# Expert 0's early load of unit 11 into a spare buffer, with re-paced PE idle turns and Pool work, and regrouped output-store semaphores

A Trainium2 kernel in raw Bass, reviewed for correctness before it was run.

## The reference

~~~python
import jax, jax.numpy as jnp
from jax import lax
import numpy as np
D_MODEL = 1024
BATCH = 1
SEQ = 1024
DEPTH = 1
DEC_BATCH = 1
DEC_SEQ = 256
PAST_LEN = 128
D_MIX = D_MODEL
D_CONV = D_MIX // 2
D_FOURIER = D_MIX - D_CONV
CONV_HEADS = 8
FOURIER_GROUPS = 8
FOURIER_GROUP_DIM = D_FOURIER // FOURIER_GROUPS
CONV_WIDTH = 3
CONV_PAD = (CONV_WIDTH - 1) // 2
D_IN = 3 * D_CONV + D_FOURIER
N_EXPERTS = 16
CAPACITY_FACTOR = 2
D_FF = 2816
EPS = 1e-6
kernel_name = "hybrid_conv_fourier_ec_encoder"
def rmsnorm(x, g):
    xf = x.astype(jnp.float32)
    var = jnp.mean(xf * xf, axis=-1, keepdims=True)
    return (xf * lax.rsqrt(var + EPS) * g.astype(jnp.float32)).astype(x.dtype)
def short_conv_mixer(u_b, u_c, u_x, conv_w):
    v = u_c * u_x
    s = v.shape[1]
    vp = jnp.pad(v, ((0, 0), (CONV_PAD, CONV_PAD), (0, 0)))
    y = conv_w[0] * vp[:, 0:s]
    for k in range(1, CONV_WIDTH):
        y = y + conv_w[k] * vp[:, k:k + s]
    return u_b * y
def fourier_mixer(u):
    bn, s, _ = u.shape
    ug = u.reshape(bn, s, FOURIER_GROUPS, FOURIER_GROUP_DIM).astype(jnp.float32)
    f = jnp.fft.fft2(ug, axes=(1, 3), norm="ortho")
    return jnp.real(f).reshape(bn, s, D_FOURIER).astype(u.dtype)
def expert_choice_moe(h, w_router, w_gate, w_up, w_down):
    bn, s, d = h.shape
    t = bn * s
    xt = h.reshape(t, d)
    logits = jnp.einsum("td,de->te", xt.astype(jnp.float32), w_router.astype(jnp.float32))
    aff = jax.nn.softmax(logits, axis=-1)
    cap = CAPACITY_FACTOR * t // N_EXPERTS
    gates, idx = lax.top_k(aff.T, cap)
    xe = jnp.take(xt, idx, axis=0)
    a = jnp.einsum("ecd,edf->ecf", xe, w_gate)
    b = jnp.einsum("ecd,edf->ecf", xe, w_up)
    ye = jnp.einsum("ecf,efd->ecd", jax.nn.silu(a) * b, w_down)
    ye = ye * gates[..., None].astype(ye.dtype)
    out = jnp.zeros_like(xt).at[idx.reshape(-1)].add(ye.reshape(-1, d))
    return out.reshape(bn, s, d)
def encoder_trunk(x, norm_mix, w_in, conv_w, g_conv, g_fourier, w_out,
                  norm_ffn, w_router, w_gate, w_up, w_down, norm_final):
    for l in range(DEPTH):
        h = rmsnorm(x, norm_mix[l])
        u = jnp.einsum("bsd,de->bse", h, w_in[l])
        u_b, u_c, u_x, u_f = jnp.split(u, [D_CONV, 2 * D_CONV, 3 * D_CONV], axis=-1)
        y_conv = rmsnorm(short_conv_mixer(u_b, u_c, u_x, conv_w[l]), g_conv[l])
        y_four = rmsnorm(fourier_mixer(u_f), g_fourier[l])
        y_mix = jnp.concatenate([y_conv, y_four], axis=-1)
        x = x + jnp.einsum("bse,ed->bsd", y_mix, w_out[l])
        x = x + expert_choice_moe(rmsnorm(x, norm_ffn[l]), w_router[l],
                                  w_gate[l], w_up[l], w_down[l])
    return rmsnorm(x, norm_final)
def setup_inputs(seed: int = 0) -> dict:
    key = jax.random.key(seed)
    ks = jax.random.split(key, 16)
    f32 = jnp.float32
    nrm = lambda k, shape, scale: jax.random.normal(k, shape, f32) * scale
    gain = lambda k, shape: 1.0 + 0.02 * jax.random.normal(k, shape, f32)
    return {
        "x_prompt": jax.random.normal(ks[0], (BATCH, SEQ, D_MODEL), f32),
        "x_sample": jax.random.normal(ks[1], (DEC_BATCH, DEC_SEQ, D_MODEL), f32),
        "norm_mix": gain(ks[2], (DEPTH, D_MODEL)),
        "w_in": nrm(ks[3], (DEPTH, D_MODEL, D_IN), D_MODEL ** -0.5),
        "conv_w": nrm(ks[4], (DEPTH, CONV_WIDTH, D_CONV), CONV_WIDTH ** -0.5),
        "g_conv": gain(ks[5], (DEPTH, D_CONV)),
        "g_fourier": gain(ks[6], (DEPTH, D_FOURIER)),
        "w_out": nrm(ks[7], (DEPTH, D_MIX, D_MODEL), D_MIX ** -0.5),
        "norm_ffn": gain(ks[8], (DEPTH, D_MODEL)),
        "w_router": nrm(ks[9], (DEPTH, D_MODEL, N_EXPERTS), D_MODEL ** -0.5),
        "w_gate": nrm(ks[10], (DEPTH, N_EXPERTS, D_MODEL, D_FF), D_MODEL ** -0.5),
        "w_up": nrm(ks[11], (DEPTH, N_EXPERTS, D_MODEL, D_FF), D_MODEL ** -0.5),
        "w_down": nrm(ks[12], (DEPTH, N_EXPERTS, D_FF, D_MODEL), D_FF ** -0.5),
        "norm_final": gain(ks[13], (D_MODEL,)),
    }
def reference(x_prompt, x_sample, norm_mix, w_in, conv_w, g_conv, g_fourier, w_out,
              norm_ffn, w_router, w_gate, w_up, w_down, norm_final):
    y_prompt = encoder_trunk(x_prompt, norm_mix, w_in, conv_w, g_conv, g_fourier, w_out,
                             norm_ffn, w_router, w_gate, w_up, w_down, norm_final)
    y_sample = encoder_trunk(x_sample, norm_mix, w_in, conv_w, g_conv, g_fourier, w_out,
                             norm_ffn, w_router, w_gate, w_up, w_down, norm_final)
    return (y_prompt, y_sample)
_drawn_inputs = setup_inputs
def setup_inputs(seed=0):
    import zlib
    import numpy as np
    out = dict(_drawn_inputs(seed))
    spreads = {}
    factors = {'g_conv': 4.461, 'g_fourier': 4.509, 'norm_ffn': 5.091, 'norm_final': 2.739}
    for name, (base, spread) in spreads.items():
        noise = np.random.default_rng([zlib.crc32(name.encode()), seed]).standard_normal(out[name].shape)
        drawn = base * np.exp(spread * noise) if base else spread * noise
        out[name] = __import__('jax').numpy.asarray(drawn.astype(out[name].dtype))
    for name, factor in factors.items():
        out[name] = (out[name] * factor).astype(out[name].dtype)
    return out
~~~

## The kernel before

This version passed the check below.

Parts that the change does not touch are left out, as marked.

~~~python
from contextlib import ExitStack
import concourse.bass as bass
import numpy as np
from concourse import mybir
F32 = mybir.dt.float32
F32R = mybir.dt.float32r
U32 = mybir.dt.uint32
ALU = mybir.AluOpType
ACT = mybir.ActivationFunctionType
AX_X = mybir.AxisListType.X
P = 128
D = 1024
SEQ, DEC = 1024, 256
T = SEQ + DEC
TILES = T // P
DH = D // 2
GROUP = 64
KD = D // P
JH = DH // P
E = 16
F = 2816
FB = F // P
HID = 4 * P
NC = F // HID + 1
INS = 4 * NC - 2
CAP, CAPS = 2 * SEQ // E, 2 * DEC // E
C = CAP + CAPS
UNITS = INS + FB // 2
FW = 2 * P
KH = KD // 2
LASTS = [1 + 4 * c for c in range(NC)]
BATCH = ((0, 1), (2, 3), (4, 5))
NB = len(BATCH)
DOWNS = (INS + 6, UNITS - 1)
ENDS = [LASTS[b[-1]] for b in BATCH] + list(DOWNS)
LAST_ENDS = ENDS[:NB] + [INS + 4, UNITS - 1]
TURNS = [min(n for n in range(len(ENDS)) if ENDS[n] > LASTS[c]) for c in range(NC)]
SAMPLE = NC + len(DOWNS)
UNIT = 2 * D
QS = P // CAPS
DQ = D // QS
RAW = 11
SPL = 3
EPS = 1e-6
HE = SEQ // 4 + 2
HO = SEQ // 4
SE = DEC // 4 + 2
SO = DEC // 4
LARGE = 2 * HE + 2 * HO
SMALL = 2 * SE + 2 * SO
HB = SEQ // 2 // P
AB_T = T
HALF = SEQ // 2
FX = 7
ROWS_STOP = {1: (0, 1, 2)}
ROWS_UNIT = {INS + 1: (3,), INS + 2: (4,), INS + 3: (5,), INS + 6: (6,), INS + 7: (7, 8), INS + 8: (9,)}
GROUPS = ((0, 4), (4, 8), (8, TILES))
HOME = (0, 1, 2, 0, 1, 2, 3, 4, 5, 6)
EARLY = 3
PROJ = 4 * JH
PT = SEQ // P
SBLK = 3 * JH
RING = 3
ENDS0 = [RAW - 2] + ENDS[1:]
PIECES = TILES // 2
def slot_of(i):
    return (i + RAW - EARLY) % RAW
def build(nc, x, norm_mix, w_in, conv_w, g_conv, g_fourier, w_out, norm_ffn, w_router, w_gate, w_up, w_down,
          norm_final, dft_d, dft_s, out):
    acc = nc.dram_tensor("acc_dram", (T, D), F32).ap()
    xn_d = nc.dram_tensor("xn_dram", (T, D), F32).ap()
# ... lines 72 to 83 left out
    with ExitStack() as ctx:
# ... lines 85 to 87 left out
        def sem(name):
            return ctx.enter_context(nc.semaphore(name))
        KB = 1024
# ... lines 91 to 105 left out
        VW = SEQ + 2
# ... lines 107 to 151 left out
        vals = at("vals", 157 * KB, [E, CAP])
        idxf = at("idxf", 157 * KB + 512, [E, CAP])
        A2 = at("A2", 100 * KB, [E, DEC])
        v2 = at("v2", 101 * KB, [E, CAPS])
        i2 = at("i2", 101 * KB + 128, [E, CAPS], U32)
        i2f = at("i2f", 101 * KB + 256, [E, CAPS])
        svals = at("svals", 102 * KB, [E, CAP])
        qidxf = at("qidxf", 103 * KB, [E, CAP])
        raw = at("raw", 117 * KB, [P, RAW, UNIT])
        spl_h = at("spl_h", 0, [P, SPL, UNIT], F32R)
        spl_l = at("spl_l", 24 * KB, [P, SPL, UNIT], F32R)
        GB = 2 * P
        g = at("g", 48 * KB, [P, FB * GB], F32R)
        gs = at("gs", 72 * KB, [P, FB, CAPS])
        xT = at("xT", 76 * KB, [P, 2, KD, P], F32R)
        xTs = at("xTs", 84 * KB, [P, KD, CAPS])
        xg = at("xg", 86 * KB, [P, D])
        xgs = at("xgs", 90 * KB, [P, DQ])
        yP = at("yP", 94 * KB, [P, D])
# ... lines 171 to 174 left out
        pvs = at("pvs", 75 * KB, [P, 2, P])
        fx = [at(f"fx{n}", o * KB, [P, D]) for n, o in enumerate((86, 90, 94, 86, 90, 94, 181, 185, 189, 193))]
        gfinq = at("gfinq", 98 * KB, [P, DQ])
        accP = at("accP", 99 * KB, [P, D])
# ... lines 179 to 209 left out
        ps = ctx.enter_context(nc.psum_tensor("ps", [P, 8, 512], F32))
# ... lines 211 to 354 left out
        def gate_bank(c):
            if c == 0:
                return bank(3)[:, FW:2 * FW]
            return bank((1, 5)[c % 2])
        def turned(c):
            return bank((3, 7)[c % 2])[:, 0:blocks(c) * P].rearrange("p (b n) -> p b n", b=blocks(c))
        def turned_s(b):
            return bank(3 if b == NB - 1 else 6)
        def batch_blocks(b):
            first = first_block(BATCH[b][0])
            return first, sum(blocks(c) for c in BATCH[b])
        def three(eng, o, a_h, a_l, b_h, b_l, first, last):
            eng.matmul(o, a_h, b_h, start=first, stop=False, skip_group_check=True)
            eng.matmul(o, a_h, b_l, start=False, stop=False, skip_group_check=True)
            return eng.matmul(o, a_l, b_h, start=False, stop=last, skip_group_check=True)
        block = ctx.enter_context(nc.Block())
        @block.sync
        def _(sp):
            def load_win(n):
                if n < JH:
                    col = 3 * DH + n * P
                else:
                    j, q = divmod(n - JH, 3)
                    col = (1, 2, 0)[q] * DH + j * P
                sp.dma_start(win_raw[:, n % 2, :, :], win_v[:, :, col:col + P]).then_inc(win_in[n % 2], 16)
            for t in range(2):
                sp.dma_start(xt[:, t, :], x_t[t]).then_inc(raw_in[t], 16)
            sp.dma_start(gmix[:, :], norm_mix[0].rearrange("(k p) -> p k", p=P), allow_slow_non_contiguous=True).then_inc(gmix_in, 16)
            load_win(0)
            for t in range(2, 5):
                sp.dma_start(xt[:, t, :], x_t[t]).then_inc(raw_in[t], 16)
            load_win(1)
            for t in range(5, TILES):
                sp.dma_start(xt[:, t, :], x_t[t]).then_inc(raw_in[t], 16)
            sp.dma_start(gm2[:, 0:JH], g_conv[0].rearrange("(k p) -> p k", p=P), allow_slow_non_contiguous=True).then_inc(const_in, 16)
            sp.dma_start(gm2[:, JH:KD], g_fourier[0].rearrange("(k p) -> p k", p=P), allow_slow_non_contiguous=True).then_inc(const_in, 16)
            for i in range(3):
                sp.dma_start(cw[:, i, :], conv_w[0, i].rearrange("(k p) -> p k", p=P), allow_slow_non_contiguous=True).then_inc(const_in, 16)
            for n in range(2, PROJ):
                sp.wait_ge(winl_ok, n - 1)
                load_win(n)
                if n == 12:
# ... lines 397 to 403 left out
            sp.wait_ge(u_done, PROJ - 1)
            sp.wait_ge(winl_ok, PROJ)
            for k in range(JH):
                if k == 2:
# ... lines 408 to 410 left out
                    sp.wait_ge(u_done, PROJ + 1)
                sp.dma_start(wof_raw[k][:, :], wout_v[JH + k]).then_inc(wof_in[k // 2], 16)
            def load_unit(e, i):
                if i < INS:
                    c = chunk_of(i)
                    w, kn = blocks(c) * P, KD // blocks(c)
                    fs = slice(first_block(c) * P, first_block(c) * P + w)
                    r = i - first_unit(c)
                    ks = slice(r * kn, (r + 1) * kn)
                    dst = raw[:, slot_of(i), :].rearrange("p (k f) -> p k f", k=kn)
                    sp.dma_start(dst[:, :, 0:w], up_v[e, :, ks, fs]).then_inc(raw_in[slot_of(i)], 16)
                    sp.dma_start(dst[:, :, w:2 * w], gate_v[e, :, ks, fs]).then_inc(raw_in[slot_of(i)], 16)
                else:
                    j = i - INS
                    src = down_v[e, :, 2 * j:2 * j + 2, :]
                    dst = raw[:, slot_of(i), :].rearrange("p (b d) -> p b d", b=2)
                    sp.dma_start(dst, src).then_inc(raw_in[slot_of(i)], 16)
            sp.wait_ge(u_done, PROJ + 1)
            sp.dma_start(gffn[:, :], norm_ffn.partition_broadcast(P)[:, 0, :]).then_inc(gffn_in, 16)
# ... lines 430 to 435 left out
            with nc.Fori(0, TILES // 2 - 1, engines=(sp.engine,), hint_back_edge=True) as tb:
                for s in range(2):
                    sp.wait_ge(x2_ok, tb * 2 + s + 2)
                    sp.dma_start(acc_t[tb * 2 + s], xr[s][:, :]).then_inc(acc_out[s], 16)
                    sp.wait_ge(xn_ok, tb * 2 + s + 3)
                    sp.dma_start(xn_t[tb * 2 + s], xn[:, s, :]).then_inc(xn_out[s], 16)
                    sp.wait_ge(acc_out[s], tb * 16 + 32)
                    sp.dma_start(xr[s][:, :], x_t[tb * 2 + s + 2]).then_inc(r_in[s], 16)
            for m in range(RING, SBLK):
# ... lines 445 to 458 left out
            sp.wait_ge(x2_ok, PT + 2)
            sp.dma_start(acc_t[PT], xr[0][:, :]).then_inc(acc_out[0], 16)
            sp.wait_ge(x1_ok, TILES + 1)
            sp.wait_ge(oc_done, PT + 2)
            load_unit(0, 8)
            load_unit(0, 9)
            load_unit(0, 10)
            sp.wait_ge(xn_ok, PT + 3)
            sp.dma_start(xn_t[PT], xn[:, 0, :]).then_inc(xn_out[0], 16)
            sp.wait_ge(x2_ok, PT + 3)
            sp.dma_start(acc_t[PT + 1], xr[1][:, :]).then_inc(acc_out[1], 16)
            sp.wait_ge(xn_ok, PT + 4)
            sp.dma_start(xn_t[PT + 1], xn[:, 1, :]).then_inc(xn_out[1], 16)
            def released(i):
                if i < INS:
                    return chunk_of(i) + 1
                return NC + min(n for n in range(len(DOWNS)) if DOWNS[n] >= i) + 1
            for i in range(RAW, UNITS):
                sp.wait_ge(pe_s, released(i - RAW))
                load_unit(0, i)
            with nc.Fori(1, E, engines=(sp.engine,), hint_back_edge=True) as e:
                for i in range(UNITS):
                    if i < RAW:
                        sp.wait_ge(pe_s, e * SAMPLE + (released(i - RAW + UNITS) - SAMPLE))
                    else:
                        sp.wait_ge(pe_s, e * SAMPLE + released(i - RAW))
                    load_unit(e, i)
            for s in range(4):
                sp.wait_ge(f_out[s], 16 * sum(min(h, 3) == s for h in HOME))
            sp.wait_ge(z_out, 32)
        @block.gpsimd
        def _(pool):
            for s, n in ((of_done, 2), (x1_ok, 1), (x2_ok, 1), (xn_ok, 2), (nT_ps, 2),
                         (acc_out[0], 16), (acc_out[1], 16), (xn_out[0], 16), (xn_out[1], 16),
                         (yS_ok, 1)):
                pool.sem_inc(s, n)
            pool.memset(ident[:, :], 0.0).then_inc(ident_ok, 1)
            pool.memset(ones[:, :], 1.0).then_inc(ident_ok, 1)
# ... lines 497 to 500 left out
            sv_ = dft_s.rearrange("h p n -> p h n")
            pool.wait_ge(xs_ok, 7)
            pool.dma_start(dd[:, :, :], dft_d.rearrange("p (h n) -> p h n", h=2)).then_inc(dd_in, 16)
            pool.dma_start(tab_h[:, :, :].rearrange("p b n -> p (b n)"), sv_[:, 0, 0:HB * LARGE]).then_inc(tab_in, 16)
            pool.dma_start(tab_l[:, :, :].rearrange("p b n -> p (b n)"), sv_[:, 1, 0:HB * LARGE]).then_inc(tab_in, 16)
            pool.dma_start(tsm[:, :, :], sv_[:, :, HB * LARGE:]).then_inc(tab_in, 16)
            pool.wait_ge(yf_ok, 8 * JH)
            pool.tensor_tensor(qf[:, :], yfour[:, 0, :], yfour[:, 0, :], ALU.mult).then_inc(qfs_ok, 1)
            for j in range(1, JH):
                pool.tensor_tensor(sqf[:, :], yfour[:, j, :], yfour[:, j, :], ALU.mult).then_inc(qfs_ok, 1)
                pool.wait_ge(qfs_ok, 2 * j)
                pool.tensor_tensor(qf[:, :], qf[:, :], sqf[:, :], ALU.add).then_inc(qfs_ok, 1)
                pool.wait_ge(qfs_ok, 2 * j + 1)
            pool.sem_inc(qf_ok, 1)
            pool.wait_ge(dd_done, PIECES * JH)
            pool.wait_ge(abl_ok, JH)
            for n in range(2):
                ks = slice(KH * n, KH * (n + 1))
                pool.tensor_tensor(hTs[n][:, :, :], hT_h[:, ks, SEQ:T].bitcast(F32), hT_l[:, ks, SEQ:T].bitcast(F32),
                                   ALU.add).then_inc(hTs_ok, 1)
            for j in range(1, JH):
                pool.wait_ge(sqc_ok, j + 1)
                if j > 1:
                    pool.wait_ge(qs_ok, j - 1)
                pool.tensor_tensor(qc[:, :], qc[:, :], sqc[:, :], ALU.add).then_inc(qs_ok, 1)
            def stage_lo(t, s):
# ... lines 527 to 611 left out
            pool.sem_inc(asked, 1)
            first_sum(PT + 1, 1)
            pool.wait_ge(listed, 2)
            for s in range(2):
                pool.wait_ge(xn_out[s], 16 * (TILES // 2 + 1))
                pool.wait_ge(acc_out[s], 16 * (TILES // 2 + 1))
            pool.indirect_dma_start(xgs[:, :], None, xn_q,
                                    bass.IndirectOffsetOnAxis(qidxT[:, 0:1], 0)).then_inc(xg_in[1], 16)
            pool.wait_ge(routed, 2)
            gather(1, 1)
            scatter(0, True)
            with nc.Fori(1, E - 1, engines=(pool.engine,), hint_back_edge=True) as e:
                gather(e + 1, e + 1)
                scatter(e)
            def load_rows(t):
                pool.dma_start(fx[t][:, :], acc_t[t]).then_inc(f_in[HOME[t]], 16)
            def store_rows(t):
                pool.wait_ge(fo_ok, t + 1)
                pool.dma_start(out_t[t], fx[t][:, :]).then_inc(f_out[min(HOME[t], 3)], 16)
            pool.wait_ge(added[0], (E - 1) * 16)
            pool.wait_ge(added[1], (E - 1) * 16)
            pool.tensor_copy(sidx[:, 0:1], idxT[:, E - 1:E]).then_inc(cg_ok, 1)
            pool.tensor_copy(sidx[:, 1:2], qidxT[:, E - 1:E]).then_inc(cg_ok, 1)
            pool.tensor_copy(cgate[:, 0:1], gateT[:, E - 1:E]).then_inc(cg_ok, 1)
            pool.tensor_copy(cgate[:, 1:2], gateT[:, E + 31:E + 32]).then_inc(cg_ok, 1)
            pool.dma_start(gfin[:, :], norm_final.partition_broadcast(P)).then_inc(gfin_in, 16)
            for q in range(QS):
                pool.dma_start(gfinq[q * CAPS:(q + 1) * CAPS, :],
# ... lines 640 to 644 left out
            for t in range(3):
                store_rows(t)
            pool.wait_ge(pe_unit, (E - 1) * UNITS + INS)
            for t in range(3, 6):
                pool.wait_ge(f_out[HOME[t]], 16)
                load_rows(t)
            pool.wait_ge(cg_ok, E * 4)
            pool.wait_ge(fs_ok, 3)
            pool.indirect_dma_start(accP[:, :], None, acc,
                                    bass.IndirectOffsetOnAxis(sidx[:, 0:1], 0)).then_inc(acc_in, 16)
            pool.indirect_dma_start(accS[:, :], None, acc_q,
                                    bass.IndirectOffsetOnAxis(sidx[:, 1:2], 0)).then_inc(acc_in, 16)
            pool.wait_ge(pe_s, (E - 1) * SAMPLE + NC + 1)
            for t in range(6, TILES):
                load_rows(t)
            for t in range(3, TILES):
                store_rows(t)
            for s in range(4):
                pool.wait_ge(f_out[s], 16 * sum(min(h, 3) == s for h in HOME))
            pool.wait_ge(z_ok, 1)
            pool.indirect_dma_start(out, bass.IndirectOffsetOnAxis(sidx[:, 0:1], 0), accP[:, :], None).then_inc(z_out, 16)
            pool.wait_ge(z_ok, 2)
            pool.indirect_dma_start(out_q, bass.IndirectOffsetOnAxis(sidx[:, 1:2], 0), accS[:, :], None).then_inc(z_out, 16)
        @block.scalar
        def _(act):
            act.wait_ge(ident_ok, 3)
            act.activation(rt2[:, 0:1], eps[:, 0:1], ACT.Sqrt)
            def square_x(t):
                s = t % 2
                act.wait_ge(raw_in[t], 16)
                if t >= 2:
                    act.wait_ge(xs_ok, t - 1)
# ... lines 677 to 850 left out
            def sample_taps(j):
                act.wait_ge(ps_ok, sample_ops(j) + 1)
                for i, dst in enumerate((tcs, us[0], us[1])):
                    act.activation(dst[:, :], vs[:, i:i + DEC], ACT.Copy, scale=cw[:, i, j:j + 1]).then_inc(t_ok, 1)
            stage_hi(0, 0)
            wo_hi(JH)
# ... lines 857 to 884 left out
            sample_part(PT + 1)
            def split_hi(e, i):
                act.wait_ge(raw_in[slot_of(i)], e * 80 + ((32, 64, 80)[i // RAW] + 16 * (slot_of(i) < TILES)))
                if isinstance(e, int) and e == 0 and i < SPL:
                    act.wait_ge(of_done, PT + 2 + 2)
                    if i == SPL - 1:
                        act.wait_ge(oc_done, PT + 2)
                else:
                    act.wait_ge(pe_unit, e * UNITS + (i - SPL + 1))
                act.activation(spl_h[:, i % SPL, :], raw[:, slot_of(i), :], ACT.Copy).then_inc(sh_ok, 1)
            def gathered_hi(n, first=0):
                act.wait_ge(xg_ps, n)
                act.activation(xT[:, 0, first:, :], bank(4, 2)[:, first * P:].rearrange("p (k c) -> p k c", k=KD - first),
                               ACT.Copy).then_inc(xTh_ok, 1)
            def gathered_quarters(n):
                act.wait_ge(xgs_ps, n)
                act.activation(xTs[:, :, :].rearrange("p (q h) c -> p h q c", q=QS),
                               bank(2)[:, 0:2 * P].rearrange("p (h q c) -> p h q c", h=2, q=QS), ACT.Copy).then_inc(xTs_ok, 1)
            def silu_p(e, c):
                act.wait_ge(pe_unit, e * UNITS + (LASTS[c] + 1))
                act.activation(sv[:, 0:blocks(c) * P], gate_bank(c), ACT.Silu).then_inc(s_ok, 1)
            def silu_s(e, b):
# ... lines 907 to 924 left out
            def row_squares(t):
                act.wait_ge(f_in[HOME[t]], 16 * (HOME[:t].count(HOME[t]) + 1))
                if t:
                    act.wait_ge(fs_ok, t)
# ... lines 929 to 936 left out
            def expert(e, last):
                first = isinstance(e, int) and e == 0
                ends = ENDS0 if first else LAST_ENDS if last else ENDS
                for i in range(UNITS):
                    if i in LASTS:
# ... lines 942 to 944 left out
                    if first and i == 3:
                        group_exp(2)
                    if first and i == 4:
                        group_rows(2)
                    if i == UNITS - 1 and not last:
                        act.wait_ge(pe_unit, e * UNITS + UNITS)
                        act.wait_ge(cg_ok, e * 4 + 4)
                        act.activation(yP[:, :], bank(0, 2), ACT.Copy, scale=cgate[:, 0:1]).then_inc(yP_ok, 1)
                    n = i + SPL
                    if first and RAW <= n <= ends[0] + SPL:
                        pass
                    elif n < UNITS:
                        split_hi(e, n)
                    elif not last:
                        split_hi(e + 1, n - UNITS)
                    if first and i == 0:
                        turned_rows(PT)
                    if first and i == 2:
                        group_logits(2)
                    if first and i == ends[0]:
                        for s in range(2):
                            act.wait_ge(xn_out[s], 16 * (TILES // 2 + 1))
                            act.wait_ge(acc_out[s], 16 * (TILES // 2 + 1))
                        gathered_quarters(1)
                    if i in ends:
                        b = ends.index(i)
                        for c in range(NC):
                            if TURNS[c] == b:
                                product_hi(e, c)
                        if 0 < b <= NB:
                            product_s(e, b - 1)
                        if last:
                            for t in ROWS_STOP.get(b, ()):
                                row_squares(t)
                            for t in ROWS_STOP.get(b, ()):
                                row_root(t)
                        if first and b == 0:
                            split_hi(e, RAW)
                            split_hi(e, RAW + 1)
                        if b < NB:
                            silu_s(e, b)
                        if b == NB and not last:
                            gathered_hi(e + 2)
                            gathered_quarters(e + 2)
                    if last:
                        for t in ROWS_UNIT.get(i, ()):
                            row_squares(t)
                            row_root(t)
                    if i == UNITS - 1 and not last:
                        act.wait_ge(pe_s, e * SAMPLE + SAMPLE)
                        act.activation(yS[:, :], bank(6)[:, 0:DQ], ACT.Copy, scale=cgate[:, 1:2]).then_inc(yS_ok, 1)
            split_hi(0, 0)
            split_hi(0, 1)
            row_root_mean(PT, 0)
            act.wait_ge(xg_half, 1)
# ... lines 1000 to 1016 left out
        def _(dve):
# ... lines 1018 to 1025 left out
            def win_lo(n):
                dve.wait_ge(winh_ok, n + 1)
                for k in range(KD):
                    last = dve.scalar_tensor_tensor(out=win_l[:, n % 2, k, :], in0=win_raw[:, n % 2, k, :],
                                                    scalar=gmix[:, k:k + 1], in1=win_h[:, n % 2, k, :].bitcast(F32),
                                                    op0=ALU.mult, op1=ALU.subtract)
                last.then_inc(winl_ok, 1)
            dve.wait_ge(gmix_in, 16)
            scale_x(0)
# ... lines 1035 to 1074 left out
            def short_waves(j):
# ... lines 1076 to 1079 left out
                H = DEC // 4
# ... lines 1081 to 1159 left out
            def group_share(n):
# ... lines 1161 to 1166 left out
                dve.tensor_tensor(aff[:, 2, a:b, :], aff[:, 1, a:b, :], mx[:, a:b].unsqueeze(2).broadcast_to([P, b - a, E]),
                                  ALU.mult).then_inc(sx_ok, 1)
            def top(h, first, count):
                A, v, idx = ((A0, v0, i0), (A1, v1, i1), (A2, v2, i2))[h]
                dve.wait_ge(A_ok, h + 1)
# ... lines 1172 to 1269 left out
                for q in range(QS):
                    dve.tensor_scalar(qidxf[:, q * CAPS:(q + 1) * CAPS], i2f[:, :], float(QS * SEQ + q), None,
                                      ALU.add).then_inc(pick_ok, 1)
            def sample_turned():
                dve.wait_ge(lists_ps, 3)
                dve.tensor_copy(qidxT[:, :], bank(6)[:, 2 * E:3 * E]).then_inc(listed, 1)
                dve.tensor_copy(gateT[:, 32:32 + E], bank(6)[:, 3 * E:4 * E]).then_inc(routed, 1)
            def split_lo(e, i):
                dve.wait_ge(sh_ok, e * UNITS + (i + 1))
                dve.tensor_tensor(spl_l[:, (i + 2) % SPL, :], raw[:, slot_of(i), :], spl_h[:, i % SPL, :].bitcast(F32),
                                  ALU.subtract).then_inc(sl_ok, 1)
            def gathered_lo(n, first=0):
                dve.wait_ge(xTh_ok, n)
                dve.tensor_tensor(xT[:, 1, first:, :], bank(4, 2)[:, first * P:].rearrange("p (k c) -> p k c", k=KD - first),
                                  xT[:, 0, first:, :].bitcast(F32), ALU.subtract).then_inc(xTl_ok, 1)
            def product(e, c):
                w = blocks(c) * P
                dve.wait_ge(s_ok, e * NC + (c + 1))
                dve.tensor_tensor(pv[:, c % 3, 0:w], sv[:, 0:w], up_bank(c), ALU.mult).then_inc(p_ok, 1)
# ... lines 1289 to 1319 left out
            def expert(e, last):
                first = isinstance(e, int) and e == 0
                ends = ENDS0 if first else LAST_ENDS if last else ENDS
                for i in range(UNITS):
                    if i in LASTS:
                        product(e, LASTS.index(i))
                    n = i + SPL
                    if first and i == 0:
                        normed(PT + 1, 1)
                    if first and i == 3:
                        group_logits(2)
                        group_shift(2)
                        group_share(2)
                    if first and i == 4:
                        top(2, 0, 2)
                    if first and i == 5:
                        top(2, 2, 2)
                        sample_lists()
                    if first and RAW <= n <= ends[0] + SPL:
                        pass
                    elif n < UNITS:
                        split_lo(e, n)
                    elif not last:
                        split_lo(e + 1, n - UNITS)
                    if first and i == 7:
                        sample_turned()
                    if i in ends:
                        b = ends.index(i)
                        for c in range(NC):
                            if TURNS[c] == b:
                                product_lo(e, c)
                        if last:
                            for t in ROWS_STOP.get(b, ()):
                                row_scale(t)
                        if first and b == 0:
                            split_lo(e, RAW)
                            split_lo(e, RAW + 1)
                        if b < NB:
                            product_s(e, b)
                        if b == NB and not last:
                            gathered_lo(e + 2)
                    if last:
                        if i == 0:
                            adder()
                        for t in ROWS_UNIT.get(i, ()):
                            row_scale(t)
            dve.memset(pvs[:, 0, :], 0.0).then_inc(pS_ok, 1)
            dve.wait_ge(asked, 1)
            split_lo(0, 0)
            sample_sum(PT, 0)
            split_lo(0, 1)
            dve.wait_ge(xTh_half, 1)
            dve.tensor_tensor(xT[:, 1, 0:KH, :], bank(4).rearrange("p (k c) -> p k c", k=KH),
# ... lines 1373 to 1381 left out
            for k, (ps_, rows_, gain) in enumerate(((bank(0, 2), accP, gfin), (bank(6)[:, 0:DQ], accS, gfinq))):
                if k == 0:
                    dve.wait_ge(pe_unit, E * UNITS)
                    dve.wait_ge(cg_ok, E * 4)
                    dve.wait_ge(acc_in, 32)
# ... lines 1387 to 1396 left out
        def _(pe):
# ... lines 1398 to 1418 left out
            def project_ahead(n, t0, t1, tiles, turns):
                u = bank(3 * n, 3)
                pe.wait_ge(hTh_ok, tiles)
                for i, (w, h) in enumerate(((win_h, hT_h), (win_l, hT_h), (win_h, hT_l))):
                    if i == 0:
                        pe.wait_ge(winh_ok, n + 1)
                    elif i == 1:
                        pe.wait_ge(winl_ok, n + 1)
                    else:
                        pe.wait_ge(hTl_ok, tiles)
# ... lines 1429 to 1477 left out
            def norm_sums(q, col, a, b, last_part):
                for t in range(a, b):
                    last = pe.matmul(bank(7)[:, col + t:col + t + 1], q[:, t * P:(t + 1) * P], ones[:, 0:1],
                                     start=True, stop=True)
                if last_part:
                    last.then_inc(nrm_ps, 1)
            def idle_turns(count, at_bank=0):
                for _ in range(count):
                    pe.transpose(bank(at_bank)[:, 0:P], ident[:, :], ident[:, :])
            pe.wait_ge(ident_ok, 4)
            idle_turns(58)
            for t in range(2):
                turn_x(t)
            idle_turns(7)
            project_ahead(0, 0, 256, 2, {(0, 7): 2, (1, 7): 3})
            project_ahead(0, 256, 512, 4, {})
            project_ahead(1, 0, 512, 4, {(0, 4): 4, (1, 3): 5, (2, 2): 6, (2, 7): 7})
            idle_turns(12, 2)
            project_ahead(0, 512, 1024, 8, {(0, 1): 8, (1, 0): 9})
            project_ahead(0, 1024, T, TILES, {})
# ... lines 1498 to 1509 left out
            for n in range(2, PROJ):
                pe.wait_ge(winl_ok, n + 1)
                if n - 2 < JH:
                    pe.wait_ge(ab_ok, 4 * (n - 1))
# ... lines 1514 to 1609 left out
            for m in range(SBLK):
                sample_block(m, routing)
            def list_turned(src, count, at_bank, col, done):
                pe.wait_ge(pick_ok, count)
                if at_bank == 7:
                    pe.wait_ge(rn_rt, 3)
# ... lines 1616 to 1651 left out
            def prompt_down(e, i):
                for b in range(2):
                    f = 2 * (i - INS) + b
                    p_lo, p_hi = g[:, f * GB:f * GB + P], g[:, f * GB + P:(f + 1) * GB]
                    for n in range(2):
                        ds = slice(b * D + n * 512, b * D + (n + 1) * 512)
                        last = three(pe, bank(n), p_hi, p_lo, spl_h[:, i % SPL, ds], spl_l[:, (i + 2) % SPL, ds],
                                     f == 0, f == FB - 1)
                last.then_inc(pe_unit, 1)
            def sample_in(e, c, n):
                w, kn = blocks(c) * P, KD // blocks(c)
                for k in range(KD):
                    i = first_unit(c) + k // kn
                    u = raw[:, slot_of(i), (k % kn) * 2 * w:(k % kn + 1) * 2 * w]
                    for q in range(QS):
                        o = bank(2)[q * CAPS:(q + 1) * CAPS, n * FW:(n + 1) * FW]
                        if c == 0:
                            o, v_ = o[:, 0:P], u[:, q * P:(q + 1) * P]
                        else:
                            v_ = u.rearrange("p (m f) -> p m f", m=2)[:, :, q * P:(q + 1) * P]
                        last = pe.matmul(o, xTs[:, k, :], v_, start=k == 0, stop=k == KD - 1, skip_group_check=True)
                last.then_inc(pe_s, 1)
            def sample_down(e, first, end):
                for i in range(first, end + 1):
                    for b in range(2):
                        f = 2 * (i - INS) + b
                        for q in range(QS):
                            last = pe.matmul(bank(6)[q * CAPS:(q + 1) * CAPS, 0:DQ], gs[:, f, :],
                                             raw[:, slot_of(i), b * D + q * DQ:b * D + (q + 1) * DQ],
                                             start=f == 0, stop=f == FB - 1, skip_group_check=True)
                last.then_inc(pe_s, 1)
# ... lines 1683 to 1689 left out
            def turn_s(e, b):
                pe.wait_ge(pS_ok, e * (NB + 1) + (b + 3))
                if b or not (isinstance(e, int) and e == 0):
                    pe.wait_ge(gs_ok, e * NB + b)
                o = 0
                for n, c in enumerate(BATCH[b]):
                    last = pe.transpose(turned_s(b)[:, o:o + P], pvs[:, n, :], ident[:, :])
                    o += blocks(c) * CAPS
                last.then_inc(sT_ok, 1)
            def expert(e, last_expert):
                later = not (isinstance(e, int) and e == 0)
                ends = LAST_ENDS if last_expert else ENDS if later else ENDS0
                for i in range(UNITS):
                    pe.wait_ge(sl_ok, e * UNITS + (i + 1))
                    if i == 0 and not later:
                        pe.wait_ge(xTl_half, 1)
                    if i == 1 and not later:
                        pe.wait_ge(xTl_ok, 1)
                    if i == 0 and later:
                        pe.wait_ge(xTl_ok, e + 1)
                        if later:
                            pe.wait_ge(gs_ok, e * NB)
                    if i == first_unit(2) and later:
                        pe.wait_ge(yP_ok, e)
                    if i < INS:
                        prompt_in(e, i)
                    else:
                        f = 2 * (i - INS) + 1
                        pe.wait_ge(gl_ok, e * NC + (min(c for c in range(NC) if first_block(c) + blocks(c) > f) + 1))
                        prompt_down(e, i)
                    if not later:
# ... lines 1721 to 1728 left out
                        if i == 8:
                            list_turned(qidxf, 10, 6, 2, False)
                            list_turned(svals, 10, 6, 3, True)
                    if i not in ends:
                        continue
                    b = ends.index(i)
                    for c in range(NC):
                        if TURNS[c] == b:
                            turn(e, c)
                    if b == 1 and later:
                        pe.wait_ge(yS_ok, e + 1)
                    if 0 < b <= NB:
                        turn_s(e, b - 1)
                    if b == NB and not last_expert:
                        gathered(e + 2)
                        gathered_quarters(e + 2)
                    if b == 0 and not later:
                        idle_turns(30, 2)
                        gathered_quarters(1)
                    if b == 0:
                        pe.wait_ge(xTs_ok, e + 1)
                    if b < NB:
                        for n, c in enumerate(BATCH[b]):
                            sample_in(e, c, n)
                    else:
                        first = INS if b == NB else ends[b - 1] + 1
                        f = 2 * (i - INS) + 1
                        pe.wait_ge(gs_ok, e * NB + (min(n for n in range(NB) if sum(batch_blocks(n)) > f) + 1))
                        sample_down(e, first, i)
            pe.wait_ge(ysl_ok, 2 * PT + 1)
# ... lines 1759 to 1801 left out
_INS = ["norm_mix", "w_in", "conv_w", "g_conv", "g_fourier", "w_out", "norm_ffn", "w_router", "w_gate", "w_up",
        "w_down", "norm_final"]
def kernel(**inputs):
# ... lines 1805 to 1813 left out
    for name, a in named.items():
        arrays[f"in_{name}_dram"] = a
        args[name] = nc.dram_tensor(f"in_{name}_dram", a.shape, mybir.dt.from_np(a.dtype), kind="ExternalInput").ap()
    args["out"] = nc.dram_tensor("out_0_dram", (T, D), F32, kind="ExternalOutput").ap()
# ... lines 1818 to 1822 left out
~~~

## The change

In expert 0, unit 11 no longer waits for its ring slot to be released. It is loaded into `spare`, which lies over a part of `g` not yet in use, so its hi/lo split can run at the ordinary place. Idle transposes move to the points where the PE would go cold, and Pool's elementwise work and first prefetch gather are held back until the Vector engine and the weight loads have advanced. At the end, `STORE` regroups the row stores so that the prompt scatter waits only for the prompt rows.

~~~diff
--- before.py
+++ after.py
@@ -55,9 +55,11 @@
 ROWS_STOP = {1: (0, 1, 2)}
 ROWS_UNIT = {INS + 1: (3,), INS + 2: (4,), INS + 3: (5,), INS + 6: (6,), INS + 7: (7, 8), INS + 8: (9,)}
 GROUPS = ((0, 4), (4, 8), (8, TILES))
 HOME = (0, 1, 2, 0, 1, 2, 3, 4, 5, 6)
+STORE = (0, 1, 2, 0, 1, 2, 0, 0, 3, 3)
 EARLY = 3
+IDLE = {7: 14, 8: 20, RAW + 1: 20}
 PROJ = 4 * JH
 PT = SEQ // P
 SBLK = 3 * JH
 RING = 3
@@ -157,8 +159,9 @@
         i2f = at("i2f", 101 * KB + 256, [E, CAPS])
         svals = at("svals", 102 * KB, [E, CAP])
         qidxf = at("qidxf", 103 * KB, [E, CAP])
         raw = at("raw", 117 * KB, [P, RAW, UNIT])
+        spare = at("spare", 64 * KB, [P, UNIT])
         spl_h = at("spl_h", 0, [P, SPL, UNIT], F32R)
         spl_l = at("spl_l", 24 * KB, [P, SPL, UNIT], F32R)
         GB = 2 * P
         g = at("g", 48 * KB, [P, FB * GB], F32R)
@@ -366,8 +369,10 @@
         def three(eng, o, a_h, a_l, b_h, b_l, first, last):
             eng.matmul(o, a_h, b_h, start=first, stop=False, skip_group_check=True)
             eng.matmul(o, a_h, b_l, start=False, stop=False, skip_group_check=True)
             return eng.matmul(o, a_l, b_h, start=False, stop=last, skip_group_check=True)
+        def unit_at(e, i):
+            return spare[:, :] if isinstance(e, int) and e == 0 and i == RAW else raw[:, slot_of(i), :]
         block = ctx.enter_context(nc.Block())
         @block.sync
         def _(sp):
             def load_win(n):
@@ -416,9 +421,9 @@
                     w, kn = blocks(c) * P, KD // blocks(c)
                     fs = slice(first_block(c) * P, first_block(c) * P + w)
                     r = i - first_unit(c)
                     ks = slice(r * kn, (r + 1) * kn)
-                    dst = raw[:, slot_of(i), :].rearrange("p (k f) -> p k f", k=kn)
+                    dst = unit_at(e, i).rearrange("p (k f) -> p k f", k=kn)
                     sp.dma_start(dst[:, :, 0:w], up_v[e, :, ks, fs]).then_inc(raw_in[slot_of(i)], 16)
                     sp.dma_start(dst[:, :, w:2 * w], gate_v[e, :, ks, fs]).then_inc(raw_in[slot_of(i)], 16)
                 else:
                     j = i - INS
@@ -472,9 +477,11 @@
             def released(i):
                 if i < INS:
                     return chunk_of(i) + 1
                 return NC + min(n for n in range(len(DOWNS)) if DOWNS[n] >= i) + 1
-            for i in range(RAW, UNITS):
+            sp.wait_ge(acc_out[1], 16 * (TILES // 2 + 1))
+            load_unit(0, RAW)
+            for i in range(RAW + 1, UNITS):
                 sp.wait_ge(pe_s, released(i - RAW))
                 load_unit(0, i)
             with nc.Fori(1, E, engines=(sp.engine,), hint_back_edge=True) as e:
                 for i in range(UNITS):
@@ -483,9 +490,9 @@
                     else:
                         sp.wait_ge(pe_s, e * SAMPLE + released(i - RAW))
                     load_unit(e, i)
             for s in range(4):
-                sp.wait_ge(f_out[s], 16 * sum(min(h, 3) == s for h in HOME))
+                sp.wait_ge(f_out[s], 16 * STORE.count(s))
             sp.wait_ge(z_out, 32)
         @block.gpsimd
         def _(pool):
             for s, n in ((of_done, 2), (x1_ok, 1), (x2_ok, 1), (xn_ok, 2), (nT_ps, 2),
@@ -506,15 +513,17 @@
             pool.dma_start(tsm[:, :, :], sv_[:, :, HB * LARGE:]).then_inc(tab_in, 16)
             pool.wait_ge(yf_ok, 8 * JH)
             pool.tensor_tensor(qf[:, :], yfour[:, 0, :], yfour[:, 0, :], ALU.mult).then_inc(qfs_ok, 1)
             for j in range(1, JH):
+                pool.wait_ge(winl_ok, JH + 4 + j)
                 pool.tensor_tensor(sqf[:, :], yfour[:, j, :], yfour[:, j, :], ALU.mult).then_inc(qfs_ok, 1)
                 pool.wait_ge(qfs_ok, 2 * j)
                 pool.tensor_tensor(qf[:, :], qf[:, :], sqf[:, :], ALU.add).then_inc(qfs_ok, 1)
                 pool.wait_ge(qfs_ok, 2 * j + 1)
             pool.sem_inc(qf_ok, 1)
             pool.wait_ge(dd_done, PIECES * JH)
             pool.wait_ge(abl_ok, JH)
+            pool.wait_ge(winl_ok, 2 * JH + 4)
             for n in range(2):
                 ks = slice(KH * n, KH * (n + 1))
                 pool.tensor_tensor(hTs[n][:, :, :], hT_h[:, ks, SEQ:T].bitcast(F32), hT_l[:, ks, SEQ:T].bitcast(F32),
                                    ALU.add).then_inc(hTs_ok, 1)
@@ -617,8 +626,9 @@
                 pool.wait_ge(acc_out[s], 16 * (TILES // 2 + 1))
             pool.indirect_dma_start(xgs[:, :], None, xn_q,
                                     bass.IndirectOffsetOnAxis(qidxT[:, 0:1], 0)).then_inc(xg_in[1], 16)
             pool.wait_ge(routed, 2)
+            pool.wait_ge(raw_in[slot_of(RAW + 1)], 64)
             gather(1, 1)
             scatter(0, True)
             with nc.Fori(1, E - 1, engines=(pool.engine,), hint_back_edge=True) as e:
                 gather(e + 1, e + 1)
@@ -626,9 +636,9 @@
             def load_rows(t):
                 pool.dma_start(fx[t][:, :], acc_t[t]).then_inc(f_in[HOME[t]], 16)
             def store_rows(t):
                 pool.wait_ge(fo_ok, t + 1)
-                pool.dma_start(out_t[t], fx[t][:, :]).then_inc(f_out[min(HOME[t], 3)], 16)
+                pool.dma_start(out_t[t], fx[t][:, :]).then_inc(f_out[STORE[t]], 16)
             pool.wait_ge(added[0], (E - 1) * 16)
             pool.wait_ge(added[1], (E - 1) * 16)
             pool.tensor_copy(sidx[:, 0:1], idxT[:, E - 1:E]).then_inc(cg_ok, 1)
             pool.tensor_copy(sidx[:, 1:2], qidxT[:, E - 1:E]).then_inc(cg_ok, 1)
@@ -658,12 +668,13 @@
             for t in range(6, TILES):
                 load_rows(t)
             for t in range(3, TILES):
                 store_rows(t)
-            for s in range(4):
-                pool.wait_ge(f_out[s], 16 * sum(min(h, 3) == s for h in HOME))
+            for s in range(3):
+                pool.wait_ge(f_out[s], 16 * STORE.count(s))
             pool.wait_ge(z_ok, 1)
             pool.indirect_dma_start(out, bass.IndirectOffsetOnAxis(sidx[:, 0:1], 0), accP[:, :], None).then_inc(z_out, 16)
+            pool.wait_ge(f_out[3], 16 * STORE.count(3))
             pool.wait_ge(z_ok, 2)
             pool.indirect_dma_start(out_q, bass.IndirectOffsetOnAxis(sidx[:, 1:2], 0), accS[:, :], None).then_inc(z_out, 16)
         @block.scalar
         def _(act):
@@ -890,9 +901,9 @@
                     if i == SPL - 1:
                         act.wait_ge(oc_done, PT + 2)
                 else:
                     act.wait_ge(pe_unit, e * UNITS + (i - SPL + 1))
-                act.activation(spl_h[:, i % SPL, :], raw[:, slot_of(i), :], ACT.Copy).then_inc(sh_ok, 1)
+                act.activation(spl_h[:, i % SPL, :], unit_at(e, i), ACT.Copy).then_inc(sh_ok, 1)
             def gathered_hi(n, first=0):
                 act.wait_ge(xg_ps, n)
                 act.activation(xT[:, 0, first:, :], bank(4, 2)[:, first * P:].rearrange("p (k c) -> p k c", k=KD - first),
                                ACT.Copy).then_inc(xTh_ok, 1)
@@ -950,9 +961,9 @@
                         act.wait_ge(pe_unit, e * UNITS + UNITS)
                         act.wait_ge(cg_ok, e * 4 + 4)
                         act.activation(yP[:, :], bank(0, 2), ACT.Copy, scale=cgate[:, 0:1]).then_inc(yP_ok, 1)
                     n = i + SPL
-                    if first and RAW <= n <= ends[0] + SPL:
+                    if first and RAW + 1 <= n <= ends[0] + SPL:
                         pass
                     elif n < UNITS:
                         split_hi(e, n)
                     elif not last:
@@ -978,9 +989,8 @@
                                 row_squares(t)
                             for t in ROWS_STOP.get(b, ()):
                                 row_root(t)
                         if first and b == 0:
-                            split_hi(e, RAW)
                             split_hi(e, RAW + 1)
                         if b < NB:
                             silu_s(e, b)
                         if b == NB and not last:
@@ -1275,9 +1285,9 @@
                 dve.tensor_copy(qidxT[:, :], bank(6)[:, 2 * E:3 * E]).then_inc(listed, 1)
                 dve.tensor_copy(gateT[:, 32:32 + E], bank(6)[:, 3 * E:4 * E]).then_inc(routed, 1)
             def split_lo(e, i):
                 dve.wait_ge(sh_ok, e * UNITS + (i + 1))
-                dve.tensor_tensor(spl_l[:, (i + 2) % SPL, :], raw[:, slot_of(i), :], spl_h[:, i % SPL, :].bitcast(F32),
+                dve.tensor_tensor(spl_l[:, (i + 2) % SPL, :], unit_at(e, i), spl_h[:, i % SPL, :].bitcast(F32),
                                   ALU.subtract).then_inc(sl_ok, 1)
             def gathered_lo(n, first=0):
                 dve.wait_ge(xTh_ok, n)
                 dve.tensor_tensor(xT[:, 1, first:, :], bank(4, 2)[:, first * P:].rearrange("p (k c) -> p k c", k=KD - first),
@@ -1334,9 +1344,9 @@
                         top(2, 0, 2)
                     if first and i == 5:
                         top(2, 2, 2)
                         sample_lists()
-                    if first and RAW <= n <= ends[0] + SPL:
+                    if first and RAW + 1 <= n <= ends[0] + SPL:
                         pass
                     elif n < UNITS:
                         split_lo(e, n)
                     elif not last:
@@ -1351,9 +1361,8 @@
                         if last:
                             for t in ROWS_STOP.get(b, ()):
                                 row_scale(t)
                         if first and b == 0:
-                            split_lo(e, RAW)
                             split_lo(e, RAW + 1)
                         if b < NB:
                             product_s(e, b)
                         if b == NB and not last:
@@ -1484,9 +1493,9 @@
             def idle_turns(count, at_bank=0):
                 for _ in range(count):
                     pe.transpose(bank(at_bank)[:, 0:P], ident[:, :], ident[:, :])
             pe.wait_ge(ident_ok, 4)
-            idle_turns(58)
+            idle_turns(34)
             for t in range(2):
                 turn_x(t)
             idle_turns(7)
             project_ahead(0, 0, 256, 2, {(0, 7): 2, (1, 7): 3})
@@ -1661,9 +1670,9 @@
             def sample_in(e, c, n):
                 w, kn = blocks(c) * P, KD // blocks(c)
                 for k in range(KD):
                     i = first_unit(c) + k // kn
-                    u = raw[:, slot_of(i), (k % kn) * 2 * w:(k % kn + 1) * 2 * w]
+                    u = unit_at(e, i)[:, (k % kn) * 2 * w:(k % kn + 1) * 2 * w]
                     for q in range(QS):
                         o = bank(2)[q * CAPS:(q + 1) * CAPS, n * FW:(n + 1) * FW]
                         if c == 0:
                             o, v_ = o[:, 0:P], u[:, q * P:(q + 1) * P]
@@ -1699,8 +1708,10 @@
             def expert(e, last_expert):
                 later = not (isinstance(e, int) and e == 0)
                 ends = LAST_ENDS if last_expert else ENDS if later else ENDS0
                 for i in range(UNITS):
+                    if not later and i in IDLE:
+                        idle_turns(IDLE[i], 6 if i < RAW else 7)
                     pe.wait_ge(sl_ok, e * UNITS + (i + 1))
                     if i == 0 and not later:
                         pe.wait_ge(xTl_half, 1)
                     if i == 1 and not later:
@@ -1742,9 +1753,8 @@
                     if b == NB and not last_expert:
                         gathered(e + 2)
                         gathered_quarters(e + 2)
                     if b == 0 and not later:
-                        idle_turns(30, 2)
                         gathered_quarters(1)
                     if b == 0:
                         pe.wait_ge(xTs_ok, e + 1)
                     if b < NB:
~~~

## The check

The check is the build for the chip, then a run in the instruction-level simulator with its race detector on. The run must end, and the outputs must be finite and agree with the reference within bounds. The ways it can end:

A. it passes
B. a data race: two accesses to the same memory (SBUF, PSUM or DRAM) that nothing orders, a PSUM bank conflict among them
C. a semaphore race: a wait that different increments can meet, or an increment or clear that is not ordered with a wait and can change what the wait sees
D. deadlock or hang: instructions wait on each other for ever, whether the build finds the cycle, the simulator stops, or the run times out
E. NaN or inf turns up in an output or on the way
F. wrong values: finite, but they differ from the reference by more than the check allows
G. a read of memory that was never written or still holds another tile's data, or an access out of bounds
H. the build refuses the kernel: no space, an operand or instruction that the hardware rules do not allow, or a check of the builder such as low-precision accumulation
I. the chip stops the program with an error

## The review, before the run

**`spare` (64–72 KB) against `g`.** `g` takes 1 KB per block from 48 KB, so `spare` covers blocks 16–21 and the 2 KB after them.
- Blocks 16 and 17 belong to chunk 4, and `TURNS[4]` is 2, so they are written at unit 21.
- The last reader of `spare` is `sample_in(0, 3)` at unit 13. It precedes `turn(0, 4)` on the PE, and `product_hi` consumes that turn.
- ACT's read is covered by `sh_ok`, which DVE's `split_lo` of unit 11 waits for. DVE's read is covered by `sl_ok` at unit 11. Safe.

**Earlier tenants of 64–72 KB.** The load follows `sp.wait_ge(xn_ok, PT + 4)` and `sp.wait_ge(acc_out[1], 16 * (TILES // 2 + 1))`. The count is 16 credit plus five stores, 96. This covers `xr[1]` and what `normed(PT + 1, 1)` reads. The complete map is not shown, so some doubt stays.

**`raw_in[8]`.** Unit 11 now increments it without the `pe_s` gate.
- `split_hi(0, 0)` waits for 48, so unit 11 must not be issued before that wait is met.
- `sample_sum(PT, 0)` follows `split_lo(0, 0)` on DVE and should feed `x2_ok`, which SP awaits before the last stores.
- The counts 48, 80 and 96 are then full totals. Safe.

**Split order.** Unit 11 is split at `i == 8`, unit 12 at `b == 0`. The skip starts at `RAW + 1`, so `sh_ok` and `sl_ok` still count in unit order. A non-integer `e` selects `raw` in `unit_at`.

**Pool's new wait on `raw_in`.** `pool.wait_ge(raw_in[slot_of(RAW + 1)], 64)` uses slot (12 + 8) % 11 = 9.
- x tile 9 gives 16, and unit 1's two DMAs bring 48.
- Unit 12's up and gate DMAs bring 64 and 80.
- ACT's formula agrees: `(32, 64, 80)[i // RAW] + 16 * (slot_of(i) < TILES)` is 80 for unit 12.
- So 64 lies between two DMAs that are in flight together, and either one can meet it. The Trainium skill's DMA page (Bandwidth & Descriptors) says completion is not FIFO per issuing engine and that two DMAs in flight on one semaphore make an intermediate count ambiguous.
- Every other visible DMA wait takes a full total of what can have been issued.
- Pool really blocks here: unit 12 is issued only after `pe_s` reaches 1, at PE unit 9, while `routed` is reached around unit 8.
- No data depends on the wait, so values stay right. A race detector that checks semaphores can still reject it; 80 would be unambiguous.

This line deserves the least trust.

**Deadlock.** Unit 12 needs `sample_in(0, 0)`, which needs the `xgs` gather, issued by Pool before the new wait. The `winl_ok` waits (9, 10, 11, then 12) count one DVE stream. Some consumers of the sums they delay are not shown.

**PSUM.** The idle turns write bank 6 before units 7 and 8, and bank 7 before unit 12.
- The sample lists land in bank 6 after unit 8's idle turns. `turn(0, 1)` uses bank 7 at unit 13.
- Before unit 7 the PE has only `sl_ok >= 7`, which does not cover ACT's `group_rows(2)`. If that reads bank 6, this is a race. Its bank is not shown.

**Output stores.** `STORE` gives totals of 64, 32, 32 and 32.
- The prompt tiles 0–7 are all on semaphores 0–2, and tiles 8 and 9 on 3.
- The mid-kernel wait for 16 on `f_out[0..2]` precedes the second stores.
- The prompt scatter may overlap the stores of tiles 8 and 9, but the rows are disjoint. The passing version already had two scatters into `out` in flight together.

**Numerics and shapes.** The same hi/lo arithmetic runs on the same bytes. `spare` is [P, 2048] F32, matching a ring slot.

A 0.31, B 0.14, C 0.45, D 0.04, E 0.01, F 0.02, G 0.01, H 0.01, I 0.01

Forecast: C.

## The result

The version failed with a semaphore race.

~~~text
SemaphoreRace: Pool (I-870) waits for semaphore $200 raw_in9 >= 64, which can be met by SP (I-380) (incremented it to 64) and also by SP (I-381) (incremented it to 80): on hardware the wait may pass after either.
~~~

## The repair

A later version passed the same check. Against the failing version:

~~~diff
--- before.py
+++ after.py
@@ -47,18 +47,19 @@
 SE = DEC // 4 + 2
 SO = DEC // 4
 LARGE = 2 * HE + 2 * HO
 SMALL = 2 * SE + 2 * SO
 HB = SEQ // 2 // P
 AB_T = T
 HALF = SEQ // 2
 FX = 7
 ROWS_STOP = {1: (0, 1, 2)}
+SQUARES = {8: 0, 10: 1, 12: 2}
 ROWS_UNIT = {INS + 1: (3,), INS + 2: (4,), INS + 3: (5,), INS + 6: (6,), INS + 7: (7, 8), INS + 8: (9,)}
 GROUPS = ((0, 4), (4, 8), (8, TILES))
 HOME = (0, 1, 2, 0, 1, 2, 3, 4, 5, 6)
 STORE = (0, 1, 2, 0, 1, 2, 0, 0, 3, 3)
 EARLY = 3
 IDLE = {7: 14, 8: 20, RAW + 1: 20}
 PROJ = 4 * JH
 PT = SEQ // P
 SBLK = 3 * JH
@@ -621,19 +622,19 @@
             pool.sem_inc(asked, 1)
             first_sum(PT + 1, 1)
             pool.wait_ge(listed, 2)
             for s in range(2):
                 pool.wait_ge(xn_out[s], 16 * (TILES // 2 + 1))
                 pool.wait_ge(acc_out[s], 16 * (TILES // 2 + 1))
             pool.indirect_dma_start(xgs[:, :], None, xn_q,
                                     bass.IndirectOffsetOnAxis(qidxT[:, 0:1], 0)).then_inc(xg_in[1], 16)
             pool.wait_ge(routed, 2)
-            pool.wait_ge(raw_in[slot_of(RAW + 1)], 64)
+            pool.wait_ge(sh_ok, RAW + 2)
             gather(1, 1)
             scatter(0, True)
             with nc.Fori(1, E - 1, engines=(pool.engine,), hint_back_edge=True) as e:
                 gather(e + 1, e + 1)
                 scatter(e)
             def load_rows(t):
                 pool.dma_start(fx[t][:, :], acc_t[t]).then_inc(f_in[HOME[t]], 16)
             def store_rows(t):
                 pool.wait_ge(fo_ok, t + 1)
@@ -962,37 +963,37 @@
                         act.wait_ge(cg_ok, e * 4 + 4)
                         act.activation(yP[:, :], bank(0, 2), ACT.Copy, scale=cgate[:, 0:1]).then_inc(yP_ok, 1)
                     n = i + SPL
                     if first and RAW + 1 <= n <= ends[0] + SPL:
                         pass
                     elif n < UNITS:
                         split_hi(e, n)
                     elif not last:
                         split_hi(e + 1, n - UNITS)
+                    if last and i in SQUARES:
+                        row_squares(SQUARES[i])
                     if first and i == 0:
                         turned_rows(PT)
                     if first and i == 2:
                         group_logits(2)
                     if first and i == ends[0]:
                         for s in range(2):
                             act.wait_ge(xn_out[s], 16 * (TILES // 2 + 1))
                             act.wait_ge(acc_out[s], 16 * (TILES // 2 + 1))
                         gathered_quarters(1)
                     if i in ends:
                         b = ends.index(i)
                         for c in range(NC):
                             if TURNS[c] == b:
                                 product_hi(e, c)
                         if 0 < b <= NB:
                             product_s(e, b - 1)
                         if last:
-                            for t in ROWS_STOP.get(b, ()):
-                                row_squares(t)
                             for t in ROWS_STOP.get(b, ()):
                                 row_root(t)
                         if first and b == 0:
                             split_hi(e, RAW + 1)
                         if b < NB:
                             silu_s(e, b)
                         if b == NB and not last:
                             gathered_hi(e + 2)
                             gathered_quarters(e + 2)
~~~

## Which parts matter

Each of these was run through the same check:

- only the part of the repair at lines 56 to 56 (from `ROWS_UNIT = {INS + 1: (3,), INS + 2: (4,), INS + 3: (5,), INS + 6: (6,`) of the failing version: failed with a semaphore race, as before
- only the part of the repair at lines 630 to 630 (from `pool.wait_ge(raw_in[slot_of(RAW + 1)], 64)`) of the failing version: passed the check
- only the part of the repair at lines 988 to 989 (from `for t in ROWS_STOP.get(b, ()):`) of the failing version: failed with a semaphore race, as before

## Why

**The fault.** Among the waits that the failing version adds on the Pool engine is one just before the first prefetch gather:

`pool.wait_ge(raw_in[slot_of(RAW + 1)], 64)`

Unit `RAW + 1` is unit 12, and `slot_of(12)` is (12 + 11 - 3) % 11 = 9, so the semaphore is `raw_in[9]`. This is the tool's `raw_in9`.

In expert 0 its value is built up as follows, as far as unit 12:
- The load of x tile 9 brings it to 16.
- Unit 1 also has slot (1 + 8) % 11 = 9. Its up and gate loads bring it to 32 and 48.
- Unit 12's up and gate loads bring it to 64 and 80.

`load_unit` issues the two loads of unit 12 as consecutive `sp.dma_start` lines. Each ends in `.then_inc(raw_in[slot_of(i)], 16)`, and no wait stands between them. Both can be in flight together.

The threshold 64 therefore lies one increment above unit 1's total and one below unit 12's. Whichever of the two loads completes first can meet it.

The tool reports this pair: "can be met by SP (I-380) (incremented it to 64) and also by SP (I-381) (incremented it to 80)". By the count above these are unit 12's up and gate loads. A Pool that passes the wait cannot tell which part of unit 12 has landed.

**What removes it.** One line of the repair does:

`pool.wait_ge(sh_ok, RAW + 2)`

In the lines shown, `sh_ok` rises by one per `split_hi`, on ACT alone and in unit order. The value 13 is reached only by the split of unit 12. That split first waits on the same semaphore for its full total. For i = 12 the expression `(32, 64, 80)[i // RAW] + 16 * (slot_of(i) < TILES)` gives 64 + 16 = 80.

So one definite increment meets the new wait, and both loads have landed by then. This cures the ambiguity rather than hiding it. Pool is held somewhat longer than before, until ACT has split unit 12.

No cycle comes of it. Unit 12's load needs `pe_s` to reach 1, which needs the `xgs` gather. Pool issues that gather before the new wait.

**What the runs of parts decide.** The replacement at line 630 alone passed the check. The part at line 56, which adds `SQUARES`, failed with the same race when applied alone. So did the part at lines 988 to 989, which takes `row_squares` out of the `ROWS_STOP` loop. The added lines `if last and i in SQUARES:` and its body were not run alone. They belong to the same move of the last expert's row squares and were not needed for the pass.

The rest of the change passed together with the line 630 replacement: `spare`, `STORE`, the `winl_ok` waits and the idle turns. None of them is a fault under this check.

**What is not settled.** Raising the threshold to 80 should also be unambiguous, because ACT already waits for that total on the same semaphore. It was not run. The version before the change passed with no such wait at this place, and the body of `gather` is left out. The wait appears to set timing only, but no run deletes it from the failing version.

## On a chip

On a chip the wait could pass after either load of unit 12 had landed, or on a mix of increments from both with neither complete, since the Trainium skill's DMA page (Bandwidth & Descriptors) says that completion is not in order per issuing engine and that an intermediate count does not tell which bytes have landed. The harm would probably be only an earlier or later start of the gather, because no visible read of unit 12 relies on this wait and the earlier version passed without it. No run on a chip is shown.

## The review in hindsight

The review named the line and the right letter. The step that decided it was to add up the increments of `raw_in[9]` as far as unit 12: 16 from x tile 9, 48 after unit 1, then 64 and 80 from unit 12's two loads. It compared these with the threshold and concluded that "64 lies between two DMAs that are in flight together, and either one can meet it". The tool printed those same two values.

It also set the new wait against ACT's formula for the same unit, which asks for 80. That showed 64 to be a partial total in this kernel's own terms. Having noted that no data depended on the wait, it still kept C as the forecast and did not take harmless values for a pass.

Its suspicion about bank 6 and `group_rows(2)` rested on a bank left out above. The version with only line 630 repaired passed, so the detector found no fault there. The remark that 80 would be unambiguous is still not run.

## What to carry to other kernels

When a wait is added on a DMA semaphore, list every increment of it with its running total, and check that the threshold is a full total and that no load beyond it can have been issued before the counted ones have landed. A threshold between two loads issued back to back on one semaphore can be met by either, and here the check rejected it although the wait appeared only to set the pace. Where another engine already waits for the full total, check whether a count that it alone raises afterwards, as `sh_ok` here, can take the place of the DMA semaphore, and whether waiting on it closes a cycle.
